# A change to a kernel

A Trainium2 kernel in Tile for eight cores. Each change is traced through the code before it is run; then its result is given, and at the end why.

## The inputs

From the reference program:

~~~python
D_MODEL = 1024
BATCH = 1
SEQ = 2048
DEPTH = 1
N_HEADS = 16
N_KV_HEADS = 4
HEAD_DIM = 64
ATTN_WIDTH = N_HEADS * HEAD_DIM
KV_WIDTH = N_KV_HEADS * HEAD_DIM
WINDOW = 128
BLOCK = 128
REL_BUCKETS = 32
REL_MAX_DIST = 128
NEG_INF = -1e30
HYENA_WIDTH = 1024
HYENA_ORDER = 2
SHORT_CONV = 3
FILTER_EMB = 33
FILTER_HIDDEN = 64
DECAY_FAST = 0.3
DECAY_SLOW = 1.5
DECAY_TARGET = 1e-2
N_BRANCHES = 2
SPLIT_SIZES = (ATTN_WIDTH, KV_WIDTH, KV_WIDTH, ATTN_WIDTH,
               (HYENA_ORDER + 1) * HYENA_WIDTH, HYENA_WIDTH, N_BRANCHES * D_MODEL)
IN_COLS = ATTN_WIDTH + 2 * KV_WIDTH + ATTN_WIDTH + (HYENA_ORDER + 1) * HYENA_WIDTH + HYENA_WIDTH + N_BRANCHES * D_MODEL
DEEPNORM_ALPHA = (2 * DEPTH) ** 0.25
DEEPNORM_BETA = (8 * DEPTH) ** -0.25
LN_EPS = 1e-5
kernel_name = "hybrid_swa_hyena_deepnorm_encoder"
_drawn_inputs = setup_float32
def setup_float32(seed: int = 0) -> dict:
    key = jax.random.key(0)
    ks = jax.random.split(key, 24)
    f32 = jnp.float32
    nrm = lambda k, shape, sc: jax.random.normal(k, shape, f32) * sc
    L_ = DEPTH
    C3 = (HYENA_ORDER + 1) * HYENA_WIDTH
    return {
        "x": nrm(ks[0], (BATCH, SEQ, D_MODEL), 1.0),
        "w_in": nrm(ks[1], (L_, D_MODEL, IN_COLS), D_MODEL ** -0.5),
        "rel_bias": nrm(ks[2], (REL_BUCKETS, N_HEADS), 0.5),
        "attn_sink": nrm(ks[3], (L_, N_HEADS), 0.5),
        "conv_w": nrm(ks[4], (L_, SHORT_CONV, C3), SHORT_CONV ** -0.5),
        "conv_b": nrm(ks[5], (L_, C3), 0.01),
        "filt_w1": nrm(ks[6], (L_, FILTER_EMB, FILTER_HIDDEN), FILTER_EMB ** -0.5),
        "filt_b1": nrm(ks[7], (L_, FILTER_HIDDEN), 0.1),
        "filt_w2": nrm(ks[8], (L_, FILTER_HIDDEN, FILTER_HIDDEN), FILTER_HIDDEN ** -0.5),
        "filt_b2": nrm(ks[9], (L_, FILTER_HIDDEN), 0.1),
        "filt_w3": nrm(ks[10], (L_, FILTER_HIDDEN, FILTER_HIDDEN), FILTER_HIDDEN ** -0.5),
        "filt_b3": nrm(ks[11], (L_, FILTER_HIDDEN), 0.1),
        "filt_w4": nrm(ks[12], (L_, FILTER_HIDDEN, 2 * HYENA_WIDTH), 0.05 * FILTER_HIDDEN ** -0.5),
        "filt_freq": 1.0 + nrm(ks[13], (L_, FILTER_HIDDEN), 0.05),
        "hyena_skip": nrm(ks[14], (L_, HYENA_WIDTH), 1.0),
        "w_branch_attn": nrm(ks[15], (L_, ATTN_WIDTH, D_MODEL), DEEPNORM_BETA * ATTN_WIDTH ** -0.5),
        "w_branch_hyena": nrm(ks[16], (L_, HYENA_WIDTH, D_MODEL), DEEPNORM_BETA * HYENA_WIDTH ** -0.5),
        "w_out": nrm(ks[17], (L_, D_MODEL, D_MODEL), DEEPNORM_BETA * D_MODEL ** -0.5),
        "ln_g": 1.0 + nrm(ks[18], (L_, D_MODEL), 0.01),
        "ln_b": nrm(ks[19], (L_, D_MODEL), 0.01),
    }
def setup_float32(seed=0):
    import zlib
    import numpy as np
    out = dict(_drawn_inputs(seed))
    spreads = {}
    factors = {'rel_bias': 8.0,
     'attn_sink': 8.0,
     'conv_b': 31.504,
     'filt_b1': 8.0,
     'filt_b2': 7.515,
     'filt_b3': 7.564,
     'filt_freq': 8.0,
     'w_branch_attn': 4.906,
     'ln_g': 33.704,
     'ln_b': 32.981}
    for name, (base, spread) in spreads.items():
        noise = np.random.default_rng([zlib.crc32(name.encode()), seed]).standard_normal(out[name].shape)
        drawn = base * np.exp(spread * noise) if base else spread * noise
        out[name] = __import__('jax').numpy.asarray(drawn.astype(out[name].dtype))
    for name, factor in factors.items():
        out[name] = (out[name] * factor).astype(out[name].dtype)
    return out
def setup_inputs():
    return {k: jnp.asarray(v).astype(jnp.bfloat16) for k, v in setup_float32(0).items()}
~~~

## The kernel

This version passes the check below. Parts that the changes do not touch are left out, as marked.

~~~python
import math
import ml_dtypes
import numpy as np
import concourse.bass as bass
from concourse import mybir
BF = mybir.dt.bfloat16
F32 = mybir.dt.float32
AF = mybir.ActivationFunctionType
ALU = mybir.AluOpType
AX = mybir.AxisListType
bf16 = ml_dtypes.bfloat16
RG = [list(range(8))]
SEQ = 2048
ALPHA = 2.0 ** 0.25
NEG = -1e30
ROUND = 1.5 * 2.0 ** 23
def input_shard_spec():
    return {"x": (None, ("core_a", "core_b", "hbm"), None)}
def _t5_bucket(rel):
    half, max_exact = 16, 8
    ret = (rel > 0).astype(np.int32) * half
    n = np.abs(rel)
    n_safe = np.maximum(n, 1).astype(np.float32)
    large = max_exact + (np.log(n_safe / max_exact) / math.log(128 / max_exact) * (half - max_exact)).astype(np.int32)
    large = np.minimum(large, half - 1)
    return (ret + np.where(n < max_exact, n, large)).astype(np.int32)
# ... lines 27 to 32 left out
    to = 2 * np.arange(512) + 1
# ... lines 34 to 65 left out
    dec = np.exp(-t.astype(np.float64) * deltas[None].astype(np.float64))
# ... lines 67 to 82 left out
def kernel(tc, ins, outs):
# ... lines 84 to 86 left out
    bvec = nc.dram_tensor("hk_bvec", [2, 512], BF)
# ... lines 88 to 91 left out
    sdma, gdma, adma = nc.sync.dma_start, nc.gpsimd.dma_start, nc.scalar.dma_start
    with tc.sbuf_pool(name="big", bufs=1) as big, tc.sbuf_pool(name="cst", bufs=1) as cst, \
# ... lines 94 to 97 left out
        def t4(name, shape=(128, SEQ), dt=BF):
            return t4p.tile(list(shape), dt, name=name, tag="t4")
        KB = 1024
        oA, oB, oC, oD, oE, oG, oM = 0, 32 * KB, 56 * KB, 80 * KB, 94 * KB, 110 * KB, 118 * KB
        epos = [oC]
        def early(name, shape, dt):
            nb = int(np.prod(shape[1:])) * (4 if dt == F32 else 2)
            t = big.tile(list(shape), dt, name=name, offset=epos[0])
            epos[0] += (nb + 31) // 32 * 32
            assert epos[0] <= oD
            return t
        xT = big.tile([128, 8, 4, 8, 64], BF, name="xT", offset=oA)
        ft = big.tile([128, 12288], BF, name="ftab", offset=oB)
        fte = ft[:, 0:4096].rearrange("p (b j s f) -> p b j s f", b=2, j=2, s=2)
        fto = ft[:, 4096:].rearrange("p (j s i a f) -> p j s i a f", j=4, s=2, i=4, a=2)
        wA = big.tile([128, 7, 8, 128], BF, name="wA", offset=oD)
        gates = big.tile([128, 16, 256], BF, name="gates", offset=oG)
        mg = big.tile([128, 8, 256], BF, name="mg", offset=oM)
        xmine = cst.tile([128, 4, 8, 64], BF, name="xmine")
        xs = [big.tile([128, 1024], BF, name=f"xs{j}", offset=oE + 8 * KB + 2 * KB * j) for j in range(2)]
        GB = {0: 4608, 1: 3584, 2: 2560, 3: 5632, 4: 0, 6: 1536}
        def load_w(g):
            if g == 5:
                half = (pid // 2) * 64
                sdma(out=wA[:, 5, :, 0:64], in_=w_in[:, :, ds(1024 + half, 64)])
                sdma(out=wA[:, 5, :, 64:128], in_=w_in[:, :, ds(1280 + half, 64)])
            else:
                sdma(out=wA[:, g, :, :], in_=w_in[:, :, ds(GB[g] + pid * 128, 128)])
        wb = {}
        def load_wb(d2):
            wb[d2] = big.tile([128, 8, 256], BF, name=f"wb{d2}", offset=oE + 4 * KB * (d2 % 4))
            c = 6656 + 256 * d2
            sdma(out=wb[d2][:], in_=w_in[:, :, c:c + 256])
        ids = cst.tile([128, 640], BF, name="ids")
        ident = ids[:, 0:128]
        adma(out=ident, in_=cn["ids"][:, 0:128])
        for j in range(2):
            sdma(out=xs[j][:], in_=x[128 * j:128 * j + 128, :])
        pid = nc.sync.partition_id()
        warm = cst.tile([1, 8], F32, name="warm")
        nc.vector.memset(warm[:], 0.0)
        nc.scalar.activation(warm[:], warm[:], AF.Silu)
        load_w(0)
        load_w(1)
        load_wb(0)
        mrow = early("mrow", [32, 128], BF)
        nc.vector.memset(mrow[:], 0.0)
        prow = early("prow", [32, 128], BF)
# ... lines 146 to 149 left out
        adma(out=w1b[:], in_=ins["filt_w1"][0])
        for i, nm in enumerate(["filt_b1", "filt_b2", "filt_b3", "filt_freq"]):
            n = 2 if i >= 2 else 1
            adma(out=mrow[i:i + 1, 0:64 * n].rearrange("a (n c) -> a n c", n=n),
                 in_=ins[nm][:, :].unsqueeze(1).to_broadcast([1, n, 64]))
# ... lines 155 to 168 left out
        def mm_psum(name):
            return pmm.tile([128, 512], F32, name=name, tag="mm")
        def ft_psum(name):
            return pft.tile([128, 512], F32, name=name, tag="ft")
        def gate_unit(d2):
            ps = mm_psum("gps")
            for a in range(2):
                for k in range(8):
                    nc.tensor.matmul(ps[:, 256 * a:256 * a + 256], wb[d2][:, k, 128 * a:128 * a + 128],
                                     xmine[:, :, k, :], start=(k == 0), stop=(k == 7))
            nc.scalar.activation(gates[:, 2 * d2:2 * d2 + 2, :].rearrange("p a b -> p (a b)"), ps[:], AF.Tanh, scale=0.5)
        with tc.manual_schedule(engines={mybir.EngineType.PE}):
            for j in range(2):
                tp = (ptr, psc)[j].tile([128, 8, 128], BF, name="xtp", tag=("tr", "sc")[j])
                for k in range(8):
                    nc.tensor.transpose(tp[:, k, :], xs[j][:, 128 * k:128 * k + 128], ident)
                for h in range(2):
                    (nc.vector.tensor_copy if h == 0 else nc.scalar.copy)(xmine[:, 2 * j + h], tp[:, :, 64 * h:64 * h + 64])
            nc.vector.tensor_copy(wA[:, 4, 0, 0:1], xmine[:, 3, 0, 0:1])
            with tc.collective(replica_groups=RG, shared_outs=[xT[:]], sems=4) as cc:
                incs = []
                for i in range(4):
                    incs.append(cc.remote_dma_broadcast_einops(xT[:, :, i], xmine[:, i], remote_sem=cc.sems[i],
                                                               repeat="R p k f -> S p R k f"))
                for i in range(4):
                    cc.wait_inc(cc.sems[i], incs[i], acquire=[xT[:, :, i]])
            for g in (4, 5):
                load_w(g)
            gate_unit(0)
            sink = cst.tile([128, 2], BF, name="sink")
            sdma(out=ids[:, 128:640], in_=cn["ids"][:, 128:640])
            sdma(out=sink[:], in_=ins["attn_sink"][0:1, ds(pid * 2, 2)].to_broadcast([128, 2]))
            w4 = early("w4", [128, 256], BF)
            w4d = ins["filt_w4"][0]
            sdma(out=w4[0:64, 0:128], in_=w4d[:, ds(pid * 128, 128)])
            sdma(out=w4[64:128, 0:128], in_=w4d[:, ds(1024 + pid * 128, 128)])
            skip = cst.tile([1, 128], BF, name="skip")
            sdma(out=skip[:], in_=ins["hyena_skip"][:, ds(pid * 128, 128)])
            load_w(6)
            rows = cst.tile([1, 512], BF, name="rows")
            sdma(out=rows[:], in_=cn["rows"][:])
            c1col = cst.tile([128, 8], BF, name="c1col")
            sdma(out=c1col[:], in_=cn["c1col"][:])
            dec = cst.tile([128, 16, 128], BF, name="dec")
            sdma(out=dec[:], in_=cn["dec"][ds(pid, 1)].rearrange("a p j c -> (a p) j c"))
            load_w(2)
            load_w(3)
            for q in range(6):
                sdma(out=ft[:, 2048 * q:2048 * q + 2048], in_=cn["ft"][:, 2048 * q:2048 * q + 2048])
            for d2 in (1, 2, 3):
                load_wb(d2)
            def proj(g, q):
                ps = mm_psum("pj")
                for k in range(8):
                    nc.tensor.matmul(ps[:], wA[:, g, k, :], xT[:, 2 * q:2 * q + 2, :, k, :],
                                     start=(k == 0), stop=(k == 7))
                return ps
            par = cst.tile([128, 32], F32, name="par")
            mpar = cst.tile([128, 32], F32, name="mpar")
            def small_params(row, dst):
                pp = ptr.tile([128, 8, 128], BF, name="pp", tag="tr")
                nc.tensor.transpose(pp[:, 0, 0:32], row[:, :], ids[0:32, 0:32])
                nc.vector.tensor_copy(dst[:], pp[:, 0, 0:32])
            conv_in = {}
            def conv_u(g):
                u = early("u", [128, SEQ + 2], BF) if g < 2 else t4("u", (128, SEQ + 2))
                nc.gpsimd.memset(u[:, 0:1], 0.0)
                nc.gpsimd.memset(u[:, SEQ + 1:SEQ + 2], 0.0)
                conv_in[g] = u
                return u
            def conv_chunk(g, q):
                u = conv_in[g] if g in conv_in else conv_u(g)
                ps = proj(g, q)
                nc.scalar.copy(u[:, 1 + 512 * q:513 + 512 * q], ps[:])
            def conv_finish(g, gi):
                u = conv_in[g]
                c0 = t4("c0")
                nc.scalar.activation(c0[:], u[:, 1:SEQ + 1], AF.Identity, scale=par[:, 3 + gi:4 + gi],
                                     bias=par[:, 9 + gi:10 + gi])
                for hh in range(2):
                    cs = slice(1024 * hh, 1024 * hh + 1024)
                    for tap, o in ((0, 0), (2, 2)):
                        tmp = wk.tile([128, 1024], BF, name="ctmp", tag="th")
                        nc.vector.tensor_scalar(tmp[:], u[:, 1024 * hh + o:1024 * hh + o + 1024],
                                                par[:, 3 * tap + gi:3 * tap + gi + 1], None, op0=ALU.mult)
                        nc.vector.tensor_add(c0[:, cs], c0[:, cs], tmp[:])
                return c0
            qT = t4("qT")
            kT = t4("kT")
            kv = t4("kv")
            vt = cst.tile([128, 16, 64], BF, name="vt")
            def q_chunk(q):
                ps = proj(4, q)
                nc.scalar.mul(qT[:, 512 * q:512 * q + 512], ps[:], 0.125)
            def kv_chunk(q):
                cs = slice(512 * q, 512 * q + 512)
                ps = proj(5, q)
                nc.vector.tensor_copy(kv[:, cs], ps[:])
            def kv_chunk2(q):
                cs = slice(512 * q, 512 * q + 512)
                ps = psc.tile([128, 512], F32, name="kdup", tag="sc")
                nc.tensor.matmul(ps[:], ids[:, 512:640], kv[:, cs], start=True, stop=True)
                nc.scalar.copy(kT[:, cs], ps[:])
                tp = ptr.tile([128, 8, 128], BF, name="vtp", tag="tr")
                for j in range(4):
                    b = 4 * q + j
                    nc.tensor.transpose(tp[:, j, 0:64], kv[64:128, 128 * b:128 * b + 128], ids[64:128, 64:128])
                nc.vector.tensor_copy(vt[:, 4 * q:4 * q + 4, :], tp[:, 0:4, 0:64])
            def silu(g, dst, q):
                ps = proj(g, q)
                nc.scalar.activation(dst[:, 512 * q:512 * q + 512], ps[:], AF.Silu)
            frs = cst.tile([128, 1], F32, name="frs")
# ... lines 281 to 287 left out
            def mlp_prep():
                small_params(mrow, mpar)
                nc.vector.tensor_scalar(frs[:], mpar[:, 3:4], 1.0 / (2 * math.pi), None, op0=ALU.mult)
                nc.vector.tensor_copy(w1[:], w1b[:])
                nc.vector.tensor_copy(w2[:], w2b[:])
                nc.vector.tensor_copy(w3[:], w3b[:].rearrange("p a b -> p (a b)"))
            def mlp_layer(l):
                w, np_ = [(w1, 64), (w2, 64), (w3, 128)][l]
                ps = ppv.tile([128, 512], F32, name="mlp", tag="pv")
                nc.tensor.matmul(ps[0:np_, 0:256], w[:], (feat if l == 0 else hh_)[:], start=True, stop=True)
                nc.vector.tensor_scalar(tt_[0:np_], ps[0:np_, 0:256], mpar[0:np_, l:l + 1], frs[0:np_],
                                        op0=ALU.add, op1=ALU.mult)
                nc.vector.tensor_scalar(kk_[0:np_], tt_[0:np_], ROUND, None, op0=ALU.add)
                nc.vector.tensor_scalar(kk_[0:np_], kk_[0:np_], ROUND, None, op0=ALU.subtract)
                nc.vector.tensor_sub(tt_[0:np_], tt_[0:np_], kk_[0:np_])
                nc.scalar.activation(hh_[:] if l < 2 else hmine[:], tt_[0:np_], AF.Sin, scale=6.2831845)
            uv = [conv_u(g)[:, 1:SEQ + 1].rearrange("p (r i f) -> p r i f", r=8, i=4) for g in range(2)]
            def conv_piece(g, i):
                ps = mm_psum("pj")
                for k in range(8):
                    nc.tensor.matmul(ps[:], wA[:, g, k, :], xT[:, :, i, k, :], start=(k == 0), stop=(k == 7))
                (nc.scalar.copy if g == 0 else nc.vector.tensor_copy)(uv[g][:, :, i, :],
                                                                      ps[:].rearrange("p (r f) -> p r f", r=8))
# ... lines 311 to 323 left out
            with tc.collective(replica_groups=RG, shared_outs=[h3[:]], sems=1) as cc:
                (r0,) = cc.sems
                inc = cc.remote_dma_broadcast_einops(h3[:], hmine[:], remote_sem=r0, repeat="R p f -> S p R f")
                cc.wait_inc(r0, inc, acquire=[h3[:]])
            ps = ppv.tile([128, 512], F32, name="bvp", tag="pv")
            nc.tensor.matmul(ps[0:2, :], rb[:], oh[:], start=True, stop=True)
# ... lines 330 to 343 left out
            bias = cst.tile([128, 2, 384], BF, name="bias")
# ... lines 345 to 348 left out
            nsink = cst.tile([128, 2], F32, name="nsink")
# ... lines 350 to 355 left out
            dt = cst.tile([128, 8, 4, 128], BF, name="dt", tag="dtpm")
            w4v = w4[:].rearrange("p (s c) -> p s c", s=2)
            h3f = h3[:].rearrange("p a b -> p (a b)")
            def samples(pr, half, jj):
                ps = ft_psum("hg")
                psv = ps[:].rearrange("p (a s c) -> p a s c", a=2, s=2)
                for a in range(2):
                    m = (pr * 2 + half) * 4 + jj + a
                    rhs = w4v if half == 0 else w4v[:, ::-1, :]
                    nc.tensor.matmul(psv[:, a], h3f[:, 128 * m:128 * m + 128], rhs, start=True, stop=True)
                m0 = (pr * 2 + half) * 4 + jj
                dv = dec[:, m0:m0 + 2, :].unsqueeze(2).to_broadcast([128, 2, 2, 128])
                o = dt[:, pr * 4 + jj:pr * 4 + jj + 2]
                o = o[:, :, 0:4:3, :] if half == 0 else o[:, :, 1:3, :]
                nc.vector.tensor_tensor(o, psv, dv, op=ALU.mult)
            def sample_fix():
                ps = ft_psum("hx")
                nc.tensor.matmul(ps[0:1, 0:256], h3f[:, 0:1], w4[:], start=True, stop=True)
                hrow = early("hrow", [1, 256], F32)
                nc.vector.tensor_copy(hrow[:], ps[0:1, 0:256])
                nc.vector.tensor_add(hrow[:, 0:128], hrow[:, 0:128], hrow[:, 128:256])
                nc.vector.scalar_tensor_tensor(dt[0:1, 0, 0], skip[:], 2.0, hrow[:, 0:128], op0=ALU.mult, op1=ALU.add)
                nc.vector.tensor_copy(dt[0:1, 0, 3], dt[0:1, 0, 1])
                nc.vector.memset(dt[0:1, 0, 1], 0.0)
            kf = cst.tile([128, 4, 2, 512], BF, name="kf")
            def butterfly(pe, po, dst):
                ee = wk.tile([128, 512], BF, name="ee", bufs=1)
                nc.scalar.copy(ee[:], pe[:])
                oo = wk.tile([128, 512], BF, name="oo", bufs=1)
                nc.scalar.copy(oo[:], po[:])
                ev = wk.tile([128, 512], BF, name="ev", bufs=1)
                nc.vector.tensor_add(ev[:, 0:256], ee[:, 0:256], ee[:, 256:512])
                nc.vector.tensor_sub(ev[:, 256:512], ee[:, 0:256], ee[:, 256:512])
                nc.vector.tensor_add(dst[:, 0], ev[:], oo[:])
                nc.vector.tensor_sub(dst[:, 1], ev[:], oo[:])
            kst = {}
            def k_even(i):
                fs = slice(128 * i, 128 * i + 128)
                pe = ft_psum("kpe")
                for b in range(2):
                    o = pe[:, 256 * b:256 * b + 256]
                    for j in range(2):
                        dd = dt[:, 2 * b + j]
                        for s in range(2):
                            nc.tensor.matmul(o, fte[:, b, j, s, fs], dd[:, 2 * s:2 * s + 2].rearrange("p s c -> p (s c)"),
                                             start=(j == 0 and s == 0), stop=(j == 1 and s == 1))
                kst[i] = pe
            def k_odd(i):
                po = ft_psum("kpo")
                for a in range(2):
                    o = po[:, 256 * a:256 * a + 256]
                    for j in range(4):
                        dd = dt[:, 4 + j]
                        for s in range(2):
                            nc.tensor.matmul(o, fto[:, j, s, i, a], dd[:, 2 * s:2 * s + 2].rearrange("p s c -> p (s c)"),
                                             start=(j == 0 and s == 0), stop=(j == 3 and s == 1))
                butterfly(kst[i], po, kf[:, i])
# ... lines 413 to 416 left out
            def a_qk(n):
                kb0, kb1 = max(0, n - 1), min(16, n + 2)
                nb = kb1 - kb0
                nk = 128 * nb
                b0 = 128 * (kb0 - n + 1)
                pool, tag = ((psc, "sc"), (pft, "ft"))[n % 2]
                sc = [pool.tile([128, 512], F32, name="sc", tag=tag) for h in range(2)]
                for h in range(2):
                    nc.tensor.matmul(sc[h][:, 0:nk], qT[64 * h:64 * h + 64, 128 * n:128 * n + 128],
                                     kT[64 * h:64 * h + 64, 128 * kb0:128 * kb1], start=True, stop=True)
                Ps, Ss = [], []
                for h in range(2):
                    S = wk.tile([128, 385], F32, name="S", bufs=2)
                    nm = wk.tile([128, 1], F32, name="nm", bufs=3)
                    nc.gpsimd.tensor_copy(S[:, nk:nk + 1], nsink[:, h:h + 1])
                    nc.vector.tensor_tensor_reduce(S[:, 0:nk], sc[h][:, 0:nk], bias[:, h, b0:b0 + nk], -1.0,
                                                   nsink[:, h:h + 1], op0=ALU.add, op1=ALU.min, accum_out=nm[:])
                    Ss.append((S, nm))
                for h in range(2):
                    S, nm = Ss[h]
                    P = wk.tile([128, 385], BF, name="P", bufs=4)
                    sm = wk.tile([128, 1], F32, name="sm")
                    nc.scalar.activation(P[:, 0:nk + 1], S[:, 0:nk + 1], AF.Exp, bias=nm[:], scale=-1.0, accum_out=sm[:])
                    rs = wk.tile([128, 1], F32, name="rs")
                    nc.vector.reciprocal(rs[:], sm[:])
                    nc.vector.tensor_scalar(P[:, 0:nk], P[:, 0:nk], rs[:], None, op0=ALU.mult)
                    Ps.append(P)
                blk[n] = (kb0, nb, Ps)
            def a_tr(n):
                kb0, nb, Ps = blk[n]
                tp = ptr.tile([128, 8, 128], BF, name="ptp", tag="tr")
                PT = wk.tile([128, 6, 128], BF, name="PT")
                for h in range(2):
                    for b in range(nb):
                        nc.tensor.transpose(tp[:, h * nb + b, :], Ps[h][:, 128 * b:128 * b + 128], ident)
                nc.scalar.copy(PT[:, 0:2 * nb, :], tp[:, 0:2 * nb, :])
                blk[n] = (kb0, nb, PT)
            pvt = {}
            def a_pv(n):
                kb0, nb, PT = blk[n]
                n4, nn = n // 4, n % 4
                if nn == 0:
                    pvt[n4] = ppv.tile([128, 512], F32, name="pv", tag="pv")
                pv = pvt[n4]
                for b in range(nb):
                    for h in range(2):
                        nc.tensor.matmul(pv[64 * h:64 * h + 64, 128 * nn:128 * nn + 128], vt[:, kb0 + b, :],
                                         PT[:, h * nb + b, :], start=(b == 0), stop=(b == nb - 1),
                                         skip_group_check=True)
                if nn == 3:
                    nc.vector.tensor_tensor(yA[:, 512 * n4:512 * n4 + 512], pv[:], ag[:, 512 * n4:512 * n4 + 512],
                                            op=ALU.mult)
# ... lines 469 to 471 left out
            def z_fold(pr, jj):
                ps = ft_psum("zf")
                for a in range(2):
                    m = jj + a
                    t0, st = (512 * (m % 2) + 2 * (m // 2), 4) if pr == 0 else (256 * m + 1, 2)
                    n = 127 * st + 1
                    o = ps[:, 256 * a:256 * a + 256]
                    nc.tensor.matmul(o, z[:, 1024 + t0:1024 + t0 + n:st], ids[:, 0:256], start=True, stop=False)
                    nc.tensor.matmul(o, zr[:, t0:t0 + n:st], ids[:, 128:384], start=False, stop=True)
                nc.scalar.copy(zt[:, pr * 4 + jj:pr * 4 + jj + 2].rearrange("p a s c -> p (a s c)"), ps[:])
            def z_zero():
                ps = ft_psum("z0")
                nc.tensor.matmul(ps[0:1, 0:256], z[:, 0:1], ids[:, 128:384], start=True, stop=True)
                nc.vector.tensor_copy(z0[:], ps[0:1, 0:256])
                nc.vector.tensor_copy(zt[0:1, 0, 1], ps[0:1, 128:256])
            z0 = cst.tile([1, 256], BF, name="z0")
            pm = cst.tile([128, 8, 2, 256], BF, name="pm", tag="dtpm")
            pme, pmo = pm[:, 0:4], pm[:, 4:8]
            def z_pair(i):
                fs = slice(128 * i, 128 * i + 128)
                pe = ft_psum("zpe")
                for b in range(2):
                    for s in range(2):
                        o = pe[:, 256 * b + 128 * s:256 * b + 128 * s + 128]
                        for j in range(2):
                            nc.tensor.matmul(o, fte[:, b, j, s, fs], zt[:, 2 * b + j, s], start=(j == 0),
                                             stop=(j == 1 and (b or s) == 1))
                        if b == 0 and s == 0:
                            nc.tensor.matmul(o, rows[:, fs], z0[:, 0:128], start=False, stop=True)
                po = ft_psum("zpo")
                for a in range(2):
                    for s in range(2):
                        o = po[:, 256 * a + 128 * s:256 * a + 128 * s + 128]
                        for j in range(4):
                            nc.tensor.matmul(o, fto[:, j, s, i, a], zt[:, 4 + j, s], start=(j == 0), stop=(j == 3))
                xf = wk.tile([128, 2, 512], BF, name="xf", bufs=1)
                butterfly(pe, po, xf)
                t1 = wk.tile([128, 2, 512], BF, name="t1", bufs=1)
                t2 = wk.tile([128, 2, 512], BF, name="t2", bufs=1)
                v4 = lambda t: t.rearrange("p h (a s c) -> p (h a) s c", a=2, s=2)
                nc.vector.tensor_mul(t1[:], xf[:], kf[:, i])
                nc.vector.tensor_mul(v4(t2[:]), v4(xf[:]), v4(kf[:, i])[:, :, ::-1, :])
                a1, a2, y4 = v4(t1[:]), v4(t2[:]), v4(xf[:])
                nc.vector.tensor_sub(y4[:, :, 0, :], a1[:, :, 0, :], a1[:, :, 1, :])
                nc.vector.tensor_add(y4[:, :, 1, :], a2[:, :, 0, :], a2[:, :, 1, :])
                nc.vector.tensor_add(t1[:, 0], xf[:, 0], xf[:, 1])
                nc.vector.tensor_sub(pmo[:, i].rearrange("p a s -> p (a s)"), xf[:, 0], xf[:, 1])
                nc.vector.tensor_add(pme[:, i, 0], t1[:, 0, 0:256], t1[:, 0, 256:512])
                nc.vector.tensor_sub(pme[:, i, 1], t1[:, 0, 0:256], t1[:, 0, 256:512])
            silu(6, ag, 0)
            for half in range(2):
                for jj in (0, 2):
                    samples(0, half, jj)
            silu(6, ag, 1)
            for half in range(2):
                for jj in (0, 2):
                    samples(1, half, jj)
            sample_fix()
            for q in (2, 3):
                silu(6, ag, q)
                z_fold(q - 2, 0)
                z_fold(q - 2, 2)
            z_zero()
            def k_pair(i):
                k_even(i)
                k_odd(i)
            k_pair(0)
            k_pair(1)
            z_pair(0)
            silu(3, sg, 0)
            k_pair(2)
            z_pair(1)
            silu(3, sg, 1)
            k_pair(3)
            z_pair(2)
            silu(3, sg, 2)
            z_pair(3)
            silu(3, sg, 3)
            it = big.tile([128, 12288], BF, name="itab", offset=oC)
            for q in range(6):
                sdma(out=it[:, 2048 * q:2048 * q + 2048], in_=cn["it"][:, 2048 * q:2048 * q + 2048])
            ite = it[:, 0:4096].rearrange("p (i s b n) -> p i s b n", i=4, s=2, b=2)
            ito = it[:, 4096:].rearrange("p (i a s n) -> p i a s n", i=4, a=2, s=2)
            yh = t4("yh")
            ic = {}
            def inv_zero():
                p0 = mm_psum("ip0")
                for i in range(4):
                    for cs in range(2):
                        nc.tensor.matmul(p0[:, 0:1], pme[:, i, 0, 128 * cs:128 * cs + 128],
                                         c1col[:, 4 * cs + i:4 * cs + i + 1], start=(i == 0 and cs == 0),
                                         stop=(i == 3 and cs == 1))
                nc.vector.tensor_copy(yh[:, 0:1], p0[:, 0:1])
            def inv_mm(pr, s):
                ps = mm_psum("inv")
                cs = slice(128 * s, 128 * s + 128)
                if pr == 0:
                    for b in range(2):
                        for i in range(4):
                            nc.tensor.matmul(ps[:, 256 * b:256 * b + 256], pme[:, i, b, cs], ite[:, i, s, b, :],
                                             start=(i == 0), stop=(i == 3))
                else:
                    for i in range(4):
                        for a in range(2):
                            nc.tensor.matmul(ps[:], pmo[:, i, a, cs], ito[:, i, a, s, :], start=(i == 0 and a == 0),
                                             stop=(i == 3 and a == 1))
                if s == 0:
                    ec = wk.tile([128, 512], F32, name="ec", tag="th")
                    nc.scalar.copy(ec[:], ps[:])
                    ic[pr] = ec
                    return
                ec, pn = ic[pr], ps
                if pr == 0:
                    for b in range(2):
                        h = slice(256 * b, 256 * b + 256)
                        e0 = 1024 - 2 * b
                        nc.vector.tensor_sub(yh[:, e0 - 1020:e0 + 1:4][:, ::-1], ec[:, h], pn[:, h])
                        nc.vector.tensor_add(yh[:, 1024 + 2 * b:1024 + 2 * b + 1021:4], ec[:, h], pn[:, h])
                else:
                    nc.vector.tensor_sub(yh[:, 1:1024:2][:, ::-1], ec[:], pn[:])
                    nc.vector.tensor_add(yh[:, 1025:2048:2], ec[:], pn[:])
            yAall = t4("yAall", (128, 8, 256))
            yHall = t4("yHall", (128, 8, 256))
            yHx = {}
            def exchange(cc, sem, src, dst):
                inc = cc.remote_dma_broadcast_einops(dst[:], src[:].rearrange("p (s f) -> p s f", s=8), remote_sem=sem,
                                                     rearrange="R p S f -> S p R f")
                cc.wait_inc(sem, inc, acquire=[dst[:]])
            def finish_h():
                yH = yHx["c"]
                nc.vector.tensor_mul(yH[:], yH[:], sg[:])
                nc.vector.tensor_mul(yH[:], yh[:], yH[:])
                with tc.collective(replica_groups=RG, shared_outs=[yHall[:]], sems=1) as cc:
                    exchange(cc, cc.sems[0], yH, yHall)
            wbo = []
            def load_branches():
                for i, nm in enumerate(["w_branch_attn", "w_branch_hyena"]):
                    t = big.tile([128, 8, 1024], BF, name=nm, offset=oA + 16 * KB * i)
                    for k in range(0, 8, 2):
                        sdma(out=t[:, k:k + 2], in_=ins[nm][0].rearrange("(k p) c -> p k c", p=128)[:, k:k + 2])
                    wbo.append(t)
            units = []
            for q in range(4):
                units.append((2.1, lambda q=q: conv_chunk(2, q)))
            units.append((0, load_branches))
            units.append((0, lambda: yHx.update(c=conv_finish(2, 0))))
# ... lines 618 to 620 left out
            units.append((2.1, lambda: inv_mm(1, 0)))
            units.append((2.1, lambda: inv_mm(1, 1)))
            units.append((0, finish_h))
            for d2 in (1, 2, 3):
                units.append((2.1, lambda d2=d2: gate_unit(d2)))
            units.append((0, lambda: [load_wb(d2) for d2 in (4, 5, 6, 7)]))
            for d2 in (4, 5, 6, 7):
                units.append((2.1, lambda d2=d2: gate_unit(d2)))
            total = sum(u[0] for u in units)
            done = [0.0]
            def fill(upto):
                while units and done[0] < upto:
                    d, f = units.pop(0)
                    f()
                    done[0] += d
            a_qk(0)
            fill(total / 18)
            a_qk(1)
            fill(total * 2 / 18)
            for n in range(16):
                a_tr(n)
                if n < 14:
                    a_qk(n + 2)
                fill(total * (n + 3) / 18 if n < 15 else 1e9)
                a_pv(n)
            wout = big.tile([128, 8, 1024], BF, name="wout", offset=oE)
            for k in range(0, 8, 2):
                sdma(out=wout[:, k:k + 2], in_=ins["w_out"][0].rearrange("(k p) c -> p k c", p=128)[:, k:k + 2])
            lgb = t4("lgb", (128, 2, 1024))
            lng, lnb = lgb[:, 0], lgb[:, 1]
            sdma(out=lng, in_=ins["ln_g"][0:1, :].to_broadcast([128, 1024]))
            sdma(out=lnb, in_=ins["ln_b"][0:1, :].to_broadcast([128, 1024]))
            xr = {}
            CH = [(0, 128), (128, 64), (192, 64)]
            for c, (t0, nt) in enumerate(CH):
                xr[c] = t4(f"xr{c}", (128, 1024))
                sdma(out=xr[c][0:nt], in_=x[t0:t0 + nt, :])
            epst = cst.tile([128, 1], F32, name="epst")
            nc.vector.memset(epst[:], 4.0 * 1e-5)
            ov = out[0].rearrange("(r t) c -> t r c", r=8)
            every = [big.tile([128, 8, 1024], BF, name="every0", offset=oB),
                     big.tile([128, 8, 1024], BF, name="every1", offset=oC),
                     big.tile([128, 8, 1024], BF, name="every2", offset=oA)]
            def branch_mm(ps, i, ysrc, d0, n, ts_):
                nt = ts_.stop - ts_.start
                for a in range(n):
                    for k in range(8):
                        nc.tensor.matmul(ps[:, nt * a:nt * a + nt], wbo[i][:, k, 128 * (d0 + a):128 * (d0 + a) + 128],
                                         ysrc[:, k, ts_], start=(k == 0), stop=(k == 7))
            def branch_h(d0):
                ps = mm_psum("bph")
                branch_mm(ps, 1, yHall, d0, 2, slice(0, 256))
                nc.vector.scalar_tensor_tensor(mg[:, d0:d0 + 2, :], gates[:, 8 + d0:10 + d0, :], 1.0,
                                               ps[:].rearrange("p (a b) -> p a b", a=2), op0=ALU.add, op1=ALU.mult)
            with tc.collective(replica_groups=RG, shared_outs=[yAall[:]], sems=1) as cc:
                exchange(cc, cc.sems[0], yA, yAall)
            for d0 in (0, 2, 4, 6):
                branch_h(d0)
            with tc.collective(replica_groups=RG, shared_outs=[e[:] for e in every], sems=3) as cc:
                for c, (t0, nt) in enumerate(CH):
                    ts_ = slice(t0, t0 + nt)
                    npk = 512 // nt
                    for d0 in range(0, 8, npk):
                        ps = mm_psum("bps")
                        branch_mm(ps, 0, yAall, d0, npk, ts_)
                        m = wk.tile([128, npk, nt], BF, name="mh", tag="xf", bufs=1)
                        nc.vector.scalar_tensor_tensor(m[:], gates[:, d0:d0 + npk, ts_], 1.0,
                                                       ps[:].rearrange("p (a b) -> p a b", a=npk),
                                                       op0=ALU.add, op1=ALU.mult)
                        nc.vector.tensor_add(mg[:, d0:d0 + npk, ts_], mg[:, d0:d0 + npk, ts_], m[:])
                    rt = t4("rt", (128, 1024), F32)
                    st = wk.tile([128, 2, 6], F32, name="st")
                    for hf in range(2):
                        po = psc.tile([128, 512], F32, name="po", tag="sc")
                        for d in range(8):
                            nc.tensor.matmul(po[0:nt], mg[:, d, ts_], wout[:, d, 512 * hf:512 * hf + 512],
                                             start=(d == 0), stop=(d == 7))
                        hs = slice(512 * hf, 512 * hf + 512)
                        nc.vector.scalar_tensor_tensor(rt[0:nt, hs], xr[c][0:nt, hs],
                                                       2.0 * ALPHA, po[0:nt], op0=ALU.mult, op1=ALU.add)
                        nc.vector.bn_stats(st[0:nt, hf], rt[0:nt, hs])
                    mv = wk.tile([128, 2], F32, name="mv")
                    nc.vector.bn_aggr(mv[0:nt], st[0:nt].rearrange("p a b -> p (a b)"))
                    rstd = wk.tile([128, 1], F32, name="rstd")
                    nc.scalar.activation(rstd[0:nt], mv[0:nt, 1:2], AF.Sqrt, bias=epst[0:nt])
                    nc.vector.reciprocal(rstd[0:nt], rstd[0:nt])
                    fin = t4("fin", (128, 1024))
                    nc.vector.scalar_tensor_tensor(rt[0:nt], rt[0:nt], mv[0:nt, 0:1], lng[0:nt], op0=ALU.subtract, op1=ALU.mult)
                    nc.vector.scalar_tensor_tensor(fin[0:nt], rt[0:nt], rstd[0:nt], lnb[0:nt], op0=ALU.mult, op1=ALU.add)
                    inc = cc.remote_dma_broadcast_einops(every[c][0:nt], fin[0:nt], remote_sem=cc.sems[c],
                                                         repeat="R p f -> S p R f")
                    cc.wait_inc(cc.sems[c], inc, acquire=[every[c][0:nt]])
                    for r in range(0, 8, 4):
                        sdma(out=ov[ts_, r:r + 4], in_=every[c][0:nt, r:r + 4])
~~~

## The check

Each version is built for the chip and then run in the instruction-level simulator with its race detector on. The run must end, and the outputs must be finite and agree with the reference within bounds. A version can fail by a data race, a semaphore race, a deadlock, NaN or inf, wrong values, a read of memory that it has not written, or a refusal by the build. The simulator fills memory that was never written with NaN and refuses most reads of bytes that still belong to an earlier tile. Tile gives a tile its slot at its first write; tiles of one tag take their slots in the order in which the code first writes them, while other ready work may be reordered; a deadlock over slots is found when the kernel is built.

## Change 1, to the kernel above

~~~diff
--- before.py
+++ after.py
@@ -139,7 +139,6 @@
         nc.scalar.activation(warm[:], warm[:], AF.Silu)
         load_w(0)
         load_w(1)
-        load_wb(0)
         mrow = early("mrow", [32, 128], BF)
         nc.vector.memset(mrow[:], 0.0)
         prow = early("prow", [32, 128], BF)
@@ -194,7 +193,6 @@
                     cc.wait_inc(cc.sems[i], incs[i], acquire=[xT[:, :, i]])
             for g in (4, 5):
                 load_w(g)
-            gate_unit(0)
             sink = cst.tile([128, 2], BF, name="sink")
             sdma(out=ids[:, 128:640], in_=cn["ids"][:, 128:640])
             sdma(out=sink[:], in_=ins["attn_sink"][0:1, ds(pid * 2, 2)].to_broadcast([128, 2]))
@@ -209,13 +207,13 @@
             sdma(out=rows[:], in_=cn["rows"][:])
             c1col = cst.tile([128, 8], BF, name="c1col")
             sdma(out=c1col[:], in_=cn["c1col"][:])
-            dec = cst.tile([128, 16, 128], BF, name="dec")
+            dec = cst.tile([128, 16, 128], BF, name="dec", tag="dec")
             sdma(out=dec[:], in_=cn["dec"][ds(pid, 1)].rearrange("a p j c -> (a p) j c"))
             load_w(2)
             load_w(3)
             for q in range(6):
                 sdma(out=ft[:, 2048 * q:2048 * q + 2048], in_=cn["ft"][:, 2048 * q:2048 * q + 2048])
-            for d2 in (1, 2, 3):
+            for d2 in range(4):
                 load_wb(d2)
             def proj(g, q):
                 ps = mm_psum("pj")
@@ -243,10 +241,10 @@
             def conv_finish(g, gi):
                 u = conv_in[g]
                 c0 = t4("c0")
-                nc.scalar.activation(c0[:], u[:, 1:SEQ + 1], AF.Identity, scale=par[:, 3 + gi:4 + gi],
-                                     bias=par[:, 9 + gi:10 + gi])
                 for hh in range(2):
                     cs = slice(1024 * hh, 1024 * hh + 1024)
+                    nc.scalar.activation(c0[:, cs], u[:, 1 + 1024 * hh:1025 + 1024 * hh], AF.Identity,
+                                         scale=par[:, 3 + gi:4 + gi], bias=par[:, 9 + gi:10 + gi])
                     for tap, o in ((0, 0), (2, 2)):
                         tmp = wk.tile([128, 1024], BF, name="ctmp", tag="th")
                         nc.vector.tensor_scalar(tmp[:], u[:, 1024 * hh + o:1024 * hh + o + 1024],
@@ -378,16 +376,20 @@
                 nc.vector.tensor_copy(dt[0:1, 0, 3], dt[0:1, 0, 1])
                 nc.vector.memset(dt[0:1, 0, 1], 0.0)
             kf = cst.tile([128, 4, 2, 512], BF, name="kf")
+            eo, bfn = [], [0]
             def butterfly(pe, po, dst):
-                ee = wk.tile([128, 512], BF, name="ee", bufs=1)
-                nc.scalar.copy(ee[:], pe[:])
-                oo = wk.tile([128, 512], BF, name="oo", bufs=1)
-                nc.scalar.copy(oo[:], po[:])
+                if not eo:
+                    eot = cst.tile([128, 4, 512], BF, name="eo", tag="dec")
+                    eo.extend(eot[:, k] for k in range(4))
+                ee, oo = eo[2 * (bfn[0] % 2)], eo[2 * (bfn[0] % 2) + 1]
+                bfn[0] += 1
+                nc.scalar.copy(ee, pe[:])
+                nc.scalar.copy(oo, po[:])
                 ev = wk.tile([128, 512], BF, name="ev", bufs=1)
                 nc.vector.tensor_add(ev[:, 0:256], ee[:, 0:256], ee[:, 256:512])
                 nc.vector.tensor_sub(ev[:, 256:512], ee[:, 0:256], ee[:, 256:512])
-                nc.vector.tensor_add(dst[:, 0], ev[:], oo[:])
-                nc.vector.tensor_sub(dst[:, 1], ev[:], oo[:])
+                nc.vector.tensor_add(dst[:, 0], ev[:], oo)
+                nc.vector.tensor_sub(dst[:, 1], ev[:], oo)
             kst = {}
             def k_even(i):
                 fs = slice(128 * i, 128 * i + 128)
@@ -504,7 +506,7 @@
                         o = po[:, 256 * a + 128 * s:256 * a + 128 * s + 128]
                         for j in range(4):
                             nc.tensor.matmul(o, fto[:, j, s, i, a], zt[:, 4 + j, s], start=(j == 0), stop=(j == 3))
-                xf = wk.tile([128, 2, 512], BF, name="xf", bufs=1)
+                xf = wk.tile([128, 2, 512], BF, name="xf")
                 butterfly(pe, po, xf)
                 t1 = wk.tile([128, 2, 512], BF, name="t1", bufs=1)
                 t2 = wk.tile([128, 2, 512], BF, name="t2", bufs=1)
@@ -535,23 +537,22 @@
             def k_pair(i):
                 k_even(i)
                 k_odd(i)
-            k_pair(0)
-            k_pair(1)
-            z_pair(0)
-            silu(3, sg, 0)
-            k_pair(2)
-            z_pair(1)
-            silu(3, sg, 1)
-            k_pair(3)
-            z_pair(2)
-            silu(3, sg, 2)
-            z_pair(3)
-            silu(3, sg, 3)
             it = big.tile([128, 12288], BF, name="itab", offset=oC)
             for q in range(6):
                 sdma(out=it[:, 2048 * q:2048 * q + 2048], in_=cn["it"][:, 2048 * q:2048 * q + 2048])
             ite = it[:, 0:4096].rearrange("p (i s b n) -> p i s b n", i=4, s=2, b=2)
             ito = it[:, 4096:].rearrange("p (i a s n) -> p i a s n", i=4, a=2, s=2)
+            for i in range(4):
+                k_pair(i)
+                if i == 3:
+                    silu(3, sg, 2)
+                    a_qk(0)
+                z_pair(i)
+                if i < 3:
+                    silu(3, sg, (0, 1, 3)[i])
+            conv_chunk(2, 0)
+            a_qk(1)
+            conv_chunk(2, 1)
             yh = t4("yh")
             ic = {}
             def inv_zero():
@@ -611,7 +612,7 @@
                         sdma(out=t[:, k:k + 2], in_=ins[nm][0].rearrange("(k p) c -> p k c", p=128)[:, k:k + 2])
                     wbo.append(t)
             units = []
-            for q in range(4):
+            for q in (2, 3):
                 units.append((2.1, lambda q=q: conv_chunk(2, q)))
             units.append((0, load_branches))
             units.append((0, lambda: yHx.update(c=conv_finish(2, 0))))
@@ -633,15 +634,11 @@
                     d, f = units.pop(0)
                     f()
                     done[0] += d
-            a_qk(0)
-            fill(total / 18)
-            a_qk(1)
-            fill(total * 2 / 18)
             for n in range(16):
                 a_tr(n)
                 if n < 14:
                     a_qk(n + 2)
-                fill(total * (n + 3) / 18 if n < 15 else 1e9)
+                fill(total * (n + 1) / 16 if n < 15 else 1e9)
                 a_pv(n)
             wout = big.tile([128, 8, 1024], BF, name="wout", offset=oE)
             for k in range(0, 8, 2):
@@ -656,11 +653,10 @@
                 xr[c] = t4(f"xr{c}", (128, 1024))
                 sdma(out=xr[c][0:nt], in_=x[t0:t0 + nt, :])
             epst = cst.tile([128, 1], F32, name="epst")
-            nc.vector.memset(epst[:], 4.0 * 1e-5)
+            nc.vector.tensor_scalar(epst[:], gates[:, 15, 255:256], 0.0, 4.0 * 1e-5, op0=ALU.mult, op1=ALU.add)
+            nc.scalar.activation(warm[:, 0:1], epst[0:1], AF.Sqrt)
             ov = out[0].rearrange("(r t) c -> t r c", r=8)
-            every = [big.tile([128, 8, 1024], BF, name="every0", offset=oB),
-                     big.tile([128, 8, 1024], BF, name="every1", offset=oC),
-                     big.tile([128, 8, 1024], BF, name="every2", offset=oA)]
+            every = [big.tile([128, 8, 1024], BF, name=f"every{c}", offset=oB + 16 * KB * c) for c in range(3)]
             def branch_mm(ps, i, ysrc, d0, n, ts_):
                 nt = ts_.stop - ts_.start
                 for a in range(n):
@@ -672,43 +668,58 @@
                 branch_mm(ps, 1, yHall, d0, 2, slice(0, 256))
                 nc.vector.scalar_tensor_tensor(mg[:, d0:d0 + 2, :], gates[:, 8 + d0:10 + d0, :], 1.0,
                                                ps[:].rearrange("p (a b) -> p a b", a=2), op0=ALU.add, op1=ALU.mult)
-            with tc.collective(replica_groups=RG, shared_outs=[yAall[:]], sems=1) as cc:
+            def branch_a(c, t0, nt):
+                ts_ = slice(t0, t0 + nt)
+                npk = 512 // nt
+                for d0 in range(0, 8, npk):
+                    ps = mm_psum("bps")
+                    branch_mm(ps, 0, yAall, d0, npk, ts_)
+                    m = wk.tile([128, npk, nt], BF, name="mh", tag="xf")
+                    nc.vector.scalar_tensor_tensor(m[:], gates[:, d0:d0 + npk, ts_], 1.0,
+                                                   ps[:].rearrange("p (a b) -> p a b", a=npk),
+                                                   op0=ALU.add, op1=ALU.mult)
+                    nc.vector.tensor_add(mg[:, d0:d0 + npk, ts_], mg[:, d0:d0 + npk, ts_], m[:])
+            fins = {}
+            def project(c, t0, nt):
+                ts_ = slice(t0, t0 + nt)
+                rt = t4("rt", (128, 1024), F32)
+                st = wk.tile([128, 2, 6], F32, name="st")
+                for hf in range(2):
+                    po = psc.tile([128, 512], F32, name="po", tag="sc")
+                    for d in range(8):
+                        nc.tensor.matmul(po[0:nt], mg[:, d, ts_], wout[:, d, 512 * hf:512 * hf + 512],
+                                         start=(d == 0), stop=(d == 7))
+                    hs = slice(512 * hf, 512 * hf + 512)
+                    nc.vector.scalar_tensor_tensor(rt[0:nt, hs], xr[c][0:nt, hs],
+                                                   2.0 * ALPHA, po[0:nt], op0=ALU.mult, op1=ALU.add)
+                    nc.vector.bn_stats(st[0:nt, hf], rt[0:nt, hs])
+                mv = wk.tile([128, 2], F32, name="mv")
+                nc.vector.bn_aggr(mv[0:nt], st[0:nt].rearrange("p a b -> p (a b)"))
+                rstd = wk.tile([128, 1], F32, name="rstd")
+                nc.scalar.activation(rstd[0:nt], mv[0:nt, 1:2], AF.Sqrt, bias=epst[0:nt])
+                nc.vector.reciprocal(rstd[0:nt], rstd[0:nt])
+                fin = t4("fin", (128, 1024))
+                nc.vector.scalar_tensor_tensor(rt[0:nt], rt[0:nt], mv[0:nt, 0:1], lng[0:nt],
+                                               op0=ALU.subtract, op1=ALU.mult)
+                nc.vector.scalar_tensor_tensor(fin[0:nt], rt[0:nt], rstd[0:nt], lnb[0:nt], op0=ALU.mult, op1=ALU.add)
+                fins[c] = fin
+            def send(c, t0, nt):
+                fin, dst = fins[c], every[c]
+                inc = cc.remote_dma_broadcast_einops(dst[0:nt], fin[0:nt], remote_sem=cc.sems[1 + c],
+                                                     repeat="R p f -> S p R f")
+                cc.wait_inc(cc.sems[1 + c], inc, acquire=[dst[0:nt]])
+                for r in range(0, 8, 4):
+                    sdma(out=ov[t0:t0 + nt, r:r + 4], in_=dst[0:nt, r:r + 4])
+            with tc.collective(replica_groups=RG, shared_outs=[yAall[:]] + [e[:] for e in every], sems=4) as cc:
                 exchange(cc, cc.sems[0], yA, yAall)
-            for d0 in (0, 2, 4, 6):
-                branch_h(d0)
-            with tc.collective(replica_groups=RG, shared_outs=[e[:] for e in every], sems=3) as cc:
-                for c, (t0, nt) in enumerate(CH):
-                    ts_ = slice(t0, t0 + nt)
-                    npk = 512 // nt
-                    for d0 in range(0, 8, npk):
-                        ps = mm_psum("bps")
-                        branch_mm(ps, 0, yAall, d0, npk, ts_)
-                        m = wk.tile([128, npk, nt], BF, name="mh", tag="xf", bufs=1)
-                        nc.vector.scalar_tensor_tensor(m[:], gates[:, d0:d0 + npk, ts_], 1.0,
-                                                       ps[:].rearrange("p (a b) -> p a b", a=npk),
-                                                       op0=ALU.add, op1=ALU.mult)
-                        nc.vector.tensor_add(mg[:, d0:d0 + npk, ts_], mg[:, d0:d0 + npk, ts_], m[:])
-                    rt = t4("rt", (128, 1024), F32)
-                    st = wk.tile([128, 2, 6], F32, name="st")
-                    for hf in range(2):
-                        po = psc.tile([128, 512], F32, name="po", tag="sc")
-                        for d in range(8):
-                            nc.tensor.matmul(po[0:nt], mg[:, d, ts_], wout[:, d, 512 * hf:512 * hf + 512],
-                                             start=(d == 0), stop=(d == 7))
-                        hs = slice(512 * hf, 512 * hf + 512)
-                        nc.vector.scalar_tensor_tensor(rt[0:nt, hs], xr[c][0:nt, hs],
-                                                       2.0 * ALPHA, po[0:nt], op0=ALU.mult, op1=ALU.add)
-                        nc.vector.bn_stats(st[0:nt, hf], rt[0:nt, hs])
-                    mv = wk.tile([128, 2], F32, name="mv")
-                    nc.vector.bn_aggr(mv[0:nt], st[0:nt].rearrange("p a b -> p (a b)"))
-                    rstd = wk.tile([128, 1], F32, name="rstd")
-                    nc.scalar.activation(rstd[0:nt], mv[0:nt, 1:2], AF.Sqrt, bias=epst[0:nt])
-                    nc.vector.reciprocal(rstd[0:nt], rstd[0:nt])
-                    fin = t4("fin", (128, 1024))
-                    nc.vector.scalar_tensor_tensor(rt[0:nt], rt[0:nt], mv[0:nt, 0:1], lng[0:nt], op0=ALU.subtract, op1=ALU.mult)
-                    nc.vector.scalar_tensor_tensor(fin[0:nt], rt[0:nt], rstd[0:nt], lnb[0:nt], op0=ALU.mult, op1=ALU.add)
-                    inc = cc.remote_dma_broadcast_einops(every[c][0:nt], fin[0:nt], remote_sem=cc.sems[c],
-                                                         repeat="R p f -> S p R f")
-                    cc.wait_inc(cc.sems[c], inc, acquire=[every[c][0:nt]])
-                    for r in range(0, 8, 4):
-                        sdma(out=ov[ts_, r:r + 4], in_=every[c][0:nt, r:r + 4])
+                for d0 in (0, 2, 4, 6):
+                    branch_h(d0)
+                branch_a(0, *CH[0])
+                project(0, *CH[0])
+                branch_a(1, *CH[1])
+                send(0, *CH[0])
+                project(1, *CH[1])
+                branch_a(2, *CH[2])
+                send(1, *CH[1])
+                project(2, *CH[2])
+                send(2, *CH[2])
~~~

### Trace

1. Hunks, in order.
 - (a) `load_wb(0)` leaves the prologue (`big`, offset oE).
 - (b) `gate_unit(0)` leaves the spot after the first collective. It used the "mm" PSUM tag and wrote `gates[:, 0:2]`.
 - (c) `dec` gets the tag "dec", and the `load_wb` loop becomes `range(4)`.
 - (d) `conv_finish` splits its Identity activation into halves.
 - (e) `butterfly` replaces `ee`/`oo` by slices of one `eo` tile in the "dec" slot.
 - (f) `xf` loses `bufs=1`.
 - (g) The k/z/silu order changes, the `it` loads come earlier, `a_qk(0)` and `a_qk(1)` move up, and `conv_chunk(2, 0)` and `conv_chunk(2, 1)` leave the filler.
 - (h) The units start at q = 2, and the pacing becomes (n+1)/16.
 - (i) `epst` is computed from `gates`, a Sqrt warm-up is added, and `every` moves to oB + 16 KB·c.
 - (j) The tail becomes `branch_a`, `project` and `send` inside one collective with four semaphores.

2. Hunks a to c, the weights. `wb[0]` sits at oE + 0 = 94 KB to 98 KB. `xs` sits at 102 to 106 KB, which is `wb[2]`'s range, and the transposes read `xs` before any of these loads in the code. Moving the load of `wb[0]` later therefore displaces nothing. The reader of `wb[0]` was `gate_unit(0)`. Which call reads it now? The units hold `for d2 in (1, 2, 3): units.append((2.1, lambda d2=d2: gate_unit(d2)))` and then `for d2 in (4, 5, 6, 7)`. No printed call has d2 = 0. This is taken up in step 8.

3. Hunk d. For hh = 0 the activation reads `u[:, 1:1025]` into `c0[:, 0:1024]`; for hh = 1 it reads `u[:, 1025:2049]` into `c0[:, 1024:2048]`. Together they are the old `u[:, 1:2049]`, and each half is written before that half's `tensor_add`. The values are unchanged.

4. Hunk e, the "dec" slot. `dec` is 16·128·2 = 4096 bytes and `eo` is 4·512·2 = 4096 bytes, so the slot keeps its size. The last read of `dec` is in `samples(1, 1, 2)`, which precedes `k_pair(0)`, the first writer of `eo`. The pairs alternate: k0 takes slices 0 and 1, z0 takes 2 and 3, k1 takes 0 and 1, up to z3 with 2 and 3. Each slice is fully copied by ScalarE before VectorE reads it, and Tile orders its reuse.

5. Hunks f and g, the slot chain. `dt` and `pm` share "dtpm" in `cst`, which has one buffer. `pm` is first written at the tail of `z_pair(0)`, but `dt` is read until the matmuls of `k_odd(3)`. Does the new order k0 z0 k1 z1 k2 z2 k3 z3 lock up?
 - z0 stops at `pmo[:, 0]`, holding `t1` and `xf` slot 0.
 - k1 writes `kf[:, 1]` and finishes. z1 fills a second `xf` and stops at `t1`, having freed its `eo` slices and `ev`.
 - k2 finishes. With two `xf` buffers z2 stops at `dst[:, 0]`, holding `ev` and slices 2 and 3. Its PSUM tiles are already free, because they were copied out.
 - k3's matmuls need only "ft" tiles, so they run. Then `dt` is released, z0's tail runs and the chain unwinds.

 PE keeps code order, and VectorE may take other ready work meanwhile. The default buffer count of `wk` is in lines left out (94 to 97). With two or more the chain closes; the removed `bufs=1` points to more than one.

6. Hunk g, the `it` load at oC. The `early` tiles lie in 56 to 80 KB. Their printed readers, among them those of `w4`, `hrow` and `u` (g below 2) in `samples`, `sample_fix` and the earlier convolution, all come before the load. `k_pair` and `z_pair` read `dt`, `kf`, `rows`, `z0`, `zt` and `ft`. The first four are in `cst`, and `ft` lies at 32 to 56 KB. The allocation of `zt` is in a line left out. `a_qk(0)` uses `psc`, `bias` and `nsink`; `a_qk(1)` takes "ft" tiles after `z_pair(3)`. P has four buffers for exactly two blocks of two heads, as before.

7. Hunk h. The units still hold chunks 2 and 3 of group 2, while chunks 0 and 1 run before the loop, so `conv_in[2]` gets all four chunks before `conv_finish(2, 0)`. At n = 15 `fill(1e9)` empties the list. `inv_mm` therefore ends before the tail, and the last unit is `gate_unit(7)`, which writes `gates[:, 14:16]`.

8. Hunk b against the readers of `gates`. The only printed writer is the Tanh in `gate_unit`: `gates[:, 2 * d2:2 * d2 + 2, :]`. With d2 = 1, 2, 3 it writes rows 2 to 7, and with 4 to 7 rows 8 to 15. Rows 0 and 1 had the removed call as writer. Could lines 618 to 620, left out, hold it? They are the same in both versions, and lie between `conv_finish` and `inv_mm(1, 0)`. A `gate_unit(0)` there would have been a second computation in the earlier version, so this is improbable, though not visible.
 - Who reads rows 0 and 1? `branch_a(0, 0, 128)` has npk = 4, and its first trip d0 = 0 reads `gates[:, 0:4, 0:128]`. `branch_a(1, ...)` and `branch_a(2, ...)` with npk = 8 read `gates[:, 0:8, ts_]`.
 - `branch_h` reads `gates[:, 8 + d0:10 + d0]`, rows 8 to 15, which are written.
 - `gates` occupies 110 to 118 KB. No other printed tile covers that range: `wb` ends at 110 KB and `mg` begins at 118 KB. Nothing ever fills rows 0 and 1.

 The loaded `wb[0]` has no consumer, which agrees. The `scalar_tensor_tensor` in `branch_a` reads never-written bytes on every schedule.

9. Hunk i. `epst` reads `gates[:, 15, 255:256]`, written by `gate_unit(7)` and finite, so 0·tanh + 4e-5 is right. `every` now covers 32 to 80 KB, over `ft` and `it`, whose last readers precede the tail; it no longer meets `wbo` at 0 to 32 KB. The warm-up activation writes one F32 element of `warm` from `epst[0:1]`, which is legal SBUF to SBUF.

10. Hunk j. `exchange` uses `cc.sems[0]` and `send` uses `cc.sems[1 + c]`, c = 0..2: four semaphores, each with one increment and one wait. `cc` is bound by the enclosing `with` before `send` runs. `fin` of chunk 0 is sent before `project(1)` takes new "t4" tiles. `mg[:, :, ts_]` is complete for each chunk before `project`.

11. Weighing. The slot chain of step 5 and the `it` move of step 6 leave small doubts that depend on lines left out. The missing `gate_unit(0)` is met on every schedule: rows 0 and 1 of `gates` have a reader and no writer. The read would return the NaN fill, and that would spread through `mg` and `wout` to the output. The forecast is a failure as a read of memory never written, with NaN as its consequence.

Verdict before the run: it reads memory that it has not written, or goes out of bounds (chance of passing: 3 in 100).

### Result

The version read memory that it had not written, or went out of bounds.

~~~text
concourse.bass_interp.WorkerFailure: Worker process crashed during simulation: 1 (exit code 1), 2 (exit code 1), 3 (exit code 1), 4 (exit code 1), 5 (exit code 1), 6 (exit code 1), 7 (exit code 1), 8 (exit code 1)
Worker 1 raised RuntimeError: Attempt to read data for sbuf tensor gates_126 (id: 9) accessed memory that's partially uninitialized
(The other workers' errors are in this exception's `raised`, and on stderr.)
~~~

## Trying a fix

Step 8 found this. The message's gates_126 is the tile `gates`: with `gate_unit(0)` removed, rows 0 and 1 are never written, so the read is partially uninitialized on all 8 workers. The unit list takes the call, before `load_wb(4)` reuses the bytes of `wb[0]`.

~~~diff
--- before.py
+++ after.py
@@ -623,5 +623,5 @@
             units.append((2.1, lambda: inv_mm(1, 1)))
             units.append((0, finish_h))
-            for d2 in (1, 2, 3):
+            for d2 in range(4):
                 units.append((2.1, lambda d2=d2: gate_unit(d2)))
             units.append((0, lambda: [load_wb(d2) for d2 in (4, 5, 6, 7)]))
~~~

Units 0 to 7 now write all 16 rows of `gates` before `branch_a` reads them. `wb[0]` is loaded, and its reader precedes `load_wb(4)` at the same offset. No space is added; `total` grows by 2.1, which only shifts the filler, and `fill(1e9)` still empties the list. What remains is a fault hidden behind the first read, perhaps in the merged collective or a left-out buffer count; the build had already accepted the slots. Chance of passing: 88 in 100.

The patched version passed the check.

The run confirms that computing rows 0 and 1 before `branch_a` ends the refused read; the patched version was not run on a chip. The patch cures the fault and keeps the rest of the change; it adds one unit to the filler. By the code, placing the call between the `a_qk` calls ahead of the loop would also fill them (not run).

## Why change 1 failed

The deciding rule is the check's own: a VectorE instruction's read of bytes that nothing wrote is refused. Before the change, the direct call after the first collective supplied the rows that the filler's two loops leave out. `range(4)` computes them from data the kernel already loads.

The results on a chip would be unreliable: the code would multiply features 0 to 255 of the attention branch by one plus whatever bytes lay there, and `wout` and the normalization would spread that over every output column (not run).

The trace in hindsight. Step 8 decided it: it listed the rows each `gate_unit` call writes and set them against the readers. One point of step 11 is false: the read did not return the NaN fill to be carried through `mg` and `wout`, because the simulator refused the read and the run ended there. Step 5 rested on a left-out buffer count of `wk`, step 6 on the unseen place of `zt`, and step 8 on the unseen lines before `inv_mm(1, 0)`. The refused read shows that those lines do not supply the missing rows. The pass of the patched version, which keeps the new k/z order and the early `it` load, settles the doubts of steps 5 and 6 for the simulator.

To carry over. When a change moves calls that each fill one slice of a shared tile into a loop elsewhere, list the indices the remaining calls cover and compare them with the slices read; a load left without a consumer is a sign of a dropped call.
